# Hybrid transformer block: top-k sparse attention, gated linear attention, gated MLP

A Trainium2 kernel in Tile, and a series of changes to it. Each change is traced through the code, then its result is given.

The kernel normalises `x`, projects it through `w_in` with high and low F32R halves on the tensor engine, and scores keys with an indexer whose 256 best per row are found by bitwise threshold searches. Sparse attention over four heads and a gated linear attention (GLA) are mixed through `w_out`, then a gated MLP runs as seven block products per pair of column groups, followed by the down projection. Most SBUF tiles share tag `g` with 33 slots, beside small rings `gs`, `raw`, `h`, `whi` and `wlo`; matmul results use four `ps` and two `pw` tiles. Generators interleave the work: `main` steps the projections, and `pump` advances the background generators in `bg` at the rates in `RATE`. Data order comes from tracked dependencies between instructions, and slot order from the order of first writes within a tag.

## The inputs

The reference program's inputs, by name, type and shape:

~~~text
x: float32 [1, 1024, 1024]
c: float32 [1, 1024]
w_mod: float32 [1, 1024, 6144]
b_mod: float32 [1, 6144]
norm1_g: float32 [1, 1024]
w_in: float32 [1, 1024, 3672]
w_gate2: float32 [1, 16, 256]
b_gate2: float32 [1, 256]
att_out_g: float32 [1, 512]
gla_out_g: float32 [1, 128]
w_out: float32 [1, 1024, 1024]
norm2_g: float32 [1, 1024]
w_gate_up: float32 [1, 1024, 5632]
w_down: float32 [1, 2816, 1024]
final_g: float32 [1024]
~~~

## The kernel

This version passes the check below. Parts that the changes do not touch are left out, as marked.

~~~python
from contextlib import ExitStack, nullcontext
import concourse.bass as bass
import concourse.tile as tile
from concourse import mybir
from concourse.masks import make_identity
from concourse._compat import with_exitstack
F32 = mybir.dt.float32
F32R = mybir.dt.float32r
BF16 = mybir.dt.bfloat16
I32 = mybir.dt.int32
U8 = mybir.dt.uint8
I8 = mybir.dt.int8
AF = mybir.ActivationFunctionType
ALU = mybir.AluOpType
P = 128
L = 1024
D = 1024
NT = L // P
KC = D // P
DFF = 2816
EPS = 1e-6
TOPK = 256
ATT_H = 4
IDX_H = 8
GLA_H = 4
DK = 64
DV = 128
NEG = -3.0e38
SEL_A, SEL_D = (7, 6, 5), (4, 3, 2)
LO_POOL = (0, 1, 6, 8)
HI_POOL = (1, 3, 7, 8)
HI_DVE = (4, 5, 6, 8, 9)
TOP_POOL = (2, 3)
DECAY_POOL = (1,)
WO_POOL = (1, 3, 5, 7)
H_ACT, H_POOL = (0, 4, 7), (0, 1, 3, 4, 6)
RATE = {"ta": (0.8, 0), "td": (0.83, 2), "gla0": (1.1, 0), "gla1": (1.12, 0),
        "mods": (1.74, 0), "side": (0.41, -2)}
PRIORITY = {"td": 40, "side": 150, "mods": -40}
PROJ_FIRST = (1, 0, 1, 0, 1, 0, 1, 0)
PROJ = 0.5
X_AHEAD = 3
H_SLOTS = {3: (0,), 5: (1,), 7: (2, 3)}
WGQ_AT = 5
GQ_AT = 2
W0_AT = 3
G1_AT = 2
OFF_BIAS = 1.0e30
AHEAD = 7
X1_AT = 2
C_Q, C_K, C_V, C_QI, C_KI, C_GQ, C_GK, C_GV, C_GO, C_GL = (
    0, 512, 1024, 1536, 2048, 2120, 2376, 2632, 3144, 3656)
@with_exitstack
def hymba_block_kernel(
# ... lines 55 to 60 left out
    norm1_g: bass.AP,
    w_in: bass.AP,
    w_gate2: bass.AP,
    b_gate2: bass.AP,
# ... lines 65 to 72 left out
):
    nc = tc.nc
    x, out = x[0], out[0]
    w_mod, w_in, w_gate2 = w_mod[0], w_in[0], w_gate2[0]
    w_out, w_gate_up, w_down = w_out[0], w_gate_up[0], w_down[0]
    cst = ctx.enter_context(tc.tile_pool(name="cst", bufs=1))
    big = ctx.enter_context(tc.tile_pool(name="big", bufs=1))
    sm = ctx.enter_context(tc.tile_pool(name="sm", bufs=4))
    psp = ctx.enter_context(tc.tile_pool(name="psp", bufs=1, space=bass.MemoryType.PSUM))
    NG, NGS, NRAW, NW = 33, 4, 2, 4
    dram = ctx.enter_context(tc.tile_pool(name="dram", bufs=1, space=bass.MemoryType.DRAM))
    gla_d = dram.tile([L, 512], F32, name="gla_d")
    mod_d = dram.tile([2, D], F32, name="mod_d")
    x1_d = dram.tile([L, D], F32, name="x1_d")
    hid_d = dram.tile([DFF, L], F32, name="hid_d")
    uid = [0]
    def nm(s):
        uid[0] += 1
        return f"{s}_{uid[0]}"
    def g(shape, dt=F32, tag="g", bufs=NG):
        return big.tile(shape, dt, tag=tag, bufs=bufs, name=nm(tag))
    def gs(shape, dt=F32):
        return g(shape, dt, tag="gs", bufs=NGS)
    def ps(shape=(P, 512)):
        return psp.tile(list(shape), F32, tag="ps", bufs=4, name=nm("ps"))
    def pw(shape=(P, 1024)):
        return psp.tile(list(shape), F32, tag="pw", bufs=2, name=nm("pw"))
    def small(n=8, dt=F32, tag="sm", bufs=4):
        return sm.tile([P, n], dt, tag=tag, bufs=bufs, name=nm(tag))
    V, A, G, T, S = nc.vector, nc.scalar, nc.gpsimd, nc.tensor, nc.sync
    ident = cst.tile([P, P], F32, name="ident")
    make_identity(nc, ident)
    ones = cst.tile([P, 1], F32, name="ones")
    G.memset(ones, 1.0)
    sel = cst.tile([P, 1], F32, name="sel")
# ... lines 108 to 110 left out
    mhalf = cst.tile([P, 16], F32, name="mhalf")
    G.memset(mhalf, -0.5)
    NROW = 79
# ... lines 114 to 118 left out
    def load_x(t):
        xt = g([P, D])
        S.dma_start(xt, x[t * P:(t + 1) * P, :])
        return xt
    def load_mod1(k):
        res = []
        for j in (1, 0):
            w = g([P, KC, P])
            S.dma_start(w, w_mod[:, j * D + k * P:j * D + (k + 1) * P].rearrange("(r p) n -> p r n", p=P))
            res.append(w)
        return res
    def load_qi(i):
        w = g([P, 2, 512])
        S.dma_start(w, w_in[2 * i * P:2 * (i + 1) * P, C_QI:C_QI + 512].rearrange("(k p) n -> p k n", p=P))
        return w
    def load_packed():
        raw = g([P, 8, P], tag="raw", bufs=NRAW)
        G.memset(raw, 0.0)
        S.dma_start(raw[:, :, 0:72], w_in[:, C_KI:C_KI + 72].rearrange("(k p) n -> p k n", p=P))
        S.dma_start(raw[:, :, 96:112], w_in[:, C_GL:C_GL + 16].rearrange("(k p) n -> p k n", p=P))
        return raw
# ... lines 140 to 151 left out
    wg2 = cst.tile([48, 256], F32, name="wg2")
    wg2 = wg2[32:48, :]
    A.dma_start(wg2, w_gate2)
    colT = cst.tile([P, NROW], F32, name="colT")
# ... lines 156 to 158 left out
    cs = cst.tile([P, KC], F32, name="cs")
    A.activation(cs, colT[:, 0:8], AF.Silu)
    cs32 = cst.tile([P, KC, 32], F32, name="cs32")
    V.tensor_copy(cs32, cs[:, :, None].to_broadcast([P, KC, 32]))
    bsc1 = cst.tile([P, KC], F32, name="bsc1")
    V.tensor_scalar(bsc1, colT[:, 37:45], 1.0, None, ALU.add)
    last = [None]
    def rstd_of(ssq, n, width):
        r = small(16, tag="rs")
        G.tensor_scalar(r[:, :width], ssq[:, :width], 1.0 / n, EPS, ALU.mult, ALU.add)
        last[0] = G.tensor_tensor(r[:, :width], r[:, :width], mhalf[:, :width], ALU.pow)
        return r
# ... lines 171 to 182 left out
    def wgroup256(src, c0, lo_eng=None, hi_eng=None):
        parts = []
        for kh in range(2):
            raw = g([P, 4, 256], tag="raw", bufs=NRAW)
            S.dma_start(raw, src[kh * 512:(kh + 1) * 512, c0:c0 + 256].rearrange("(k p) n -> p k n", p=P))
            parts.append(wsplit(raw, [P, 4, 256], lo_eng, hi_eng=hi_eng))
        return lambda k, sl: (parts[k // 4][0][:, k % 4, sl], parts[k // 4][1][:, k % 4, sl])
    def wgroup128(src, c0, lo_eng=None, ring=True, hi_eng=None):
        raw = g([P, 8, 128], tag="raw", bufs=NRAW)
        S.dma_start(raw, src[:, c0:c0 + 128].rearrange("(k p) n -> p k n", p=P))
        hi, lo = wsplit(raw, [P, 8, 128], lo_eng, ring, hi_eng=hi_eng)
        return lambda k, sl: (hi[:, k, sl], lo[:, k, sl])
    def chain_T(pt, w, sl, mh, ml, mcols):
        for k in range(KC):
            wh, wl = w(k, sl)
            rh, rl = mh[k // 2][:, k % 2, mcols], ml[k // 2][:, k % 2, mcols]
            T.matmul(pt, lhsT=wh, rhs=rh, start=(k == 0), stop=False)
            T.matmul(pt, lhsT=wh, rhs=rl, start=False, stop=False)
            T.matmul(pt, lhsT=wl, rhs=rh, start=False, stop=(k == KC - 1))
    def chain_N(pt, w, sl, t):
        hf, cols = t // 4, slice((t % 4) * P, (t % 4) * P + P)
        for k in range(KC):
            wh, wl = w(k, sl)
            rh, rl = hh[hf, k // 2][:, k % 2, cols], hl[hf, k // 2][:, k % 2, cols]
            T.matmul(pt, lhsT=rh, rhs=wh, start=(k == 0), stop=False)
            T.matmul(pt, lhsT=rl, rhs=wh, start=False, stop=False)
            T.matmul(pt, lhsT=rh, rhs=wl, start=False, stop=(k == KC - 1))
    def hT(hf):
        return [hh[hf, i] for i in range(4)], [hl[hf, i] for i in range(4)]
    gg1 = cst.tile([P, KC], F32, name="gg1")
    sh1 = cst.tile([P, KC], F32, name="sh1")
    def norm1_rows(t):
        ssq = small(1, tag="ssq")
        jk = g([P, D], BF16, tag="h", bufs=4)
        A.activation(jk, xts[t], AF.Square, accum_out=ssq)
        r = rstd_of(ssq, D, 1)
        V.tensor_scalar(xts[t], xts[t], r[:, 0:1], None, ALU.mult)
    def norm1_T(hf, k):
        p = ps()
        for i in range(4):
            T.transpose(p[:, i * P:(i + 1) * P], xts[4 * hf + i][:, k * P:(k + 1) * P], ident)
        return p
# ... lines 225 to 251 left out
    def sq(h, t):
        r = slice((t % 2) * P, (t % 2) * P + P) if t < 4 else slice((t - 4) * P, (t - 3) * P)
        return SQ0[h // 4][:, h % 4, r] if t < 4 else SQ1[h // 2][:, h % 2, r]
    def packed_out(hf, pt):
        r = slice(hf * 512, hf * 512 + 512)
        A.copy(KH[0:64, r], pt[0:64, :])
        A.copy(KH[64:128, r], pt[0:64, :])
        V.tensor_tensor(KL[0:64, r], pt[0:64, :], KH[0:64, r].bitcast(F32), ALU.subtract)
        V.tensor_tensor(KL[64:128, r], pt[0:64, :], KH[0:64, r].bitcast(F32), ALU.subtract)
        A.copy(wT[:, r], pt[64:72, :])
        A.copy(glr[:, r], pt[96:112, :])
    def qidx_out(ch, hf, pt):
        a, b = 2 * ch, 2 * ch + 1
        if hf == 0:
            sa, sb = SQ0[a // 4][:, a % 4, :], SQ0[b // 4][:, b % 4, :]
        else:
            sa, sb = SQ1[ch][:, 0, :], SQ1[ch][:, 1, :]
        A.copy(sa[0:64], pt[0:64, :])
        A.copy(sb[64:128], pt[64:128, :])
        V.tensor_tensor(sa[64:128], pt[0:64, :], sa[0:64].bitcast(F32), ALU.subtract)
        V.tensor_tensor(sb[0:64], pt[64:128, :], sb[64:128].bitcast(F32), ALU.subtract)
    def proj_T_plain(w, dst, scale=None):
        for hf in range(2):
            pt = ps()
            chain_T(pt, w, slice(0, 128), *hT(hf), slice(0, 512))
            r = slice(hf * 512, hf * 512 + 512)
            if scale is None:
                A.copy(dst[:, r], pt)
            else:
                A.mul(dst[:, r], pt, scale)
            yield
    def proj_N_plain(w, dst):
        for t in range(NT):
            pt = ps()
            chain_N(pt[:, :256], w, slice(0, 256), t)
            A.copy(dst[t // 4][:, t % 4, :], pt[:, :256])
            yield
    bg = {}
    def pump():
        for name in list(bg):
            it, rate, due = bg[name]
            due += rate
            while due >= 1:
                due -= 1
                with tc.high_priority(PRIORITY[name]) if name in PRIORITY else nullcontext():
                    end = next(it, "end") == "end"
                if end:
                    del bg[name]
                    break
            else:
                bg[name] = (it, rate, due)
    def drain(name):
        if name in bg:
            for _ in bg.pop(name)[0]:
                pass
    def gate(p, w):
        drain(f"gla{p}")
        yield from gate_proj(p, w)
    def v_proj(p, w):
        vt[p] = [g([P, 4, 256]) for _ in range(2)]
        yield from proj_N_plain(w, vt[p])
    gqk, gvt, vt, qk = {}, {}, {}, {}
    def gqk_proj(p, i, w):
        gqk[p, i] = g([P, L])
        yield from proj_T_plain(w, gqk[p, i], None if i else 0.125)
    def gv_proj(p, w):
        while len(bTs) < p + 1:
            bTs.append(gla_decay(len(bTs)))
        gvt[p] = [g([P, 4, 256]) for _ in range(2)]
        if p == 0:
            bg["gla0"] = (gla_pair(0, gqk[0, 0], gqk[0, 1], gvt[0], bTs[0]), *RATE["gla0"])
        yield from proj_N_plain(w, gvt[p])
        if p == 1:
            drain("gla0")
            bg["gla1"] = (gla_pair(1, gqk[1, 0], gqk[1, 1], gvt[1], bTs[1]), *RATE["gla1"])
    def qk_proj(h, i, w):
        hi, lo = g([P, L], F32R), g([P, L], F32R)
        qk[h, i] = (hi, lo)
        for hf in range(2):
            pt = ps()
            chain_T(pt, w, slice(0, 128), *hT(hf), slice(0, 512))
            r = slice(hf * 512, hf * 512 + 512)
            A.copy(hi[:, r], pt)
            V.tensor_tensor(lo[:, r], pt, hi[:, r].bitcast(F32), ALU.subtract)
            yield
    def job_qk(h, i):
        return (lambda: wgroup128(w_in, (C_Q, C_K)[i] + h * P), lambda w: qk_proj(h, i, w))
    def low(n):
        return G if n in LO_POOL else V
    def high(n):
        return G if n in HI_POOL else V if n in HI_DVE else None
    jobs = []
    for p in range(2):
        for i in range(2):
            le, he = low(3 * p + i), high(3 * p + i)
            jobs.append((lambda p=p, i=i, le=le, he=he: wgroup128(w_in, (C_GQ, C_GK)[i] + p * P, le, hi_eng=he),
                         lambda w, p=p, i=i: gqk_proj(p, i, w)))
        le, he = low(3 * p + 2), high(3 * p + 2)
        jobs.append((lambda p=p, le=le, he=he: wgroup256(w_in, C_GV + p * 256, le, he), lambda w, p=p: gv_proj(p, w)))
    for kind, p in (("go", 0), ("v", 0), ("v", 1), ("go", 1)):
        c0, fn = (C_GO, gate) if kind == "go" else (C_V, v_proj)
        le, he = low(len(jobs)), high(len(jobs))
        jobs.append((lambda c0=c0, p=p, le=le, he=he: wgroup256(w_in, c0 + p * 256, le, he), lambda w, fn=fn, p=p: fn(p, w)))
    for h in range(ATT_H):
        for i in range(2):
            jobs.append(job_qk(h, i))
    def units(jobs, started):
        w = None
        for n, (_, go) in enumerate(jobs):
            nw = jobs[n + 1][0]() if n + 1 < len(jobs) else None
            yield from (go(w) if n else started)
            w = nw
    for t in range(4):
        norm1_rows(t)
    xT = {}
    def x_T(k):
        if k % 2 == 0:
            xT[k // 2] = gs([P, 2, 512])
        (A.copy if k % 2 else V.tensor_copy)(xT[k // 2][:, k % 2, :], norm1_T(0, k))
    for k in range(X_AHEAD):
        x_T(k)
    wpk = None
    wqi = {}
    pacc = ps()
    qacc = [pw(), pw()]
    qv = [qacc[ch // 2][:, (ch % 2) * 512:(ch % 2) * 512 + 256] for ch in range(4)]
    def idx_mm(k):
        rh, rl = hh[0, k // 2][:, k % 2, :], hl[0, k // 2][:, k % 2, :]
        for pt, (wh, wl), r in [(pacc, wpk(k), slice(0, 512))] + [
                (qv[ch], wq(k, slice(ch * P, (ch + 1) * P)), slice(256, 512)) for ch in range(4)]:
            T.matmul(pt, lhsT=wh, rhs=rh[:, r], start=(k == 0), stop=False)
            T.matmul(pt, lhsT=wh, rhs=rl[:, r], start=False, stop=False)
            T.matmul(pt, lhsT=wl, rhs=rh[:, r], start=False, stop=(k == KC - 1))
    def wq(k, sl):
        hi, lo = wqi[k // 2]
        return hi[:, k % 2, sl], lo[:, k % 2, sl]
# ... lines 388 to 409 left out
    with tc.issue_after(last[0].ins):
        dmin = cst.tile([P, P], F32, name="dmin")
# ... lines 412 to 414 left out
        bias01 = cst.tile([P, 2 * P], BF16, name="bias01")
# ... lines 416 to 419 left out
    KH = g([P, L], F32R)
    KL = g([P, L], F32R)
# ... lines 422 to 435 left out
    sc7, sc6, sc5, sc42, sc3 = [g([P, L]) for _ in range(5)]
    score = {7: sc7, 6: sc6[:, :896], 5: sc5[:, :768], 4: sc42[:, :640], 2: sc42[:, 640:1024], 3: sc3[:, :512]}
    def chunks(w):
        if w <= 512:
            return [(0, max(w, 256))]
        if w == 640:
            return [(0, 512), (512, 256)]
        return [(0, 512), (512, max(w - 512, 256))]
    def scores(t):
        W = (t + 1) * P
        acc = score[t]
        for h in range(IDX_H):
            pt = pw()
            lh = sq(h, t)
            for c0, n in chunks(W):
                T.matmul(pt[:, c0:c0 + n], lhsT=lh, rhs=KH[:, c0:c0 + n], start=True, stop=False)
                T.matmul(pt[:, c0:c0 + n], lhsT=lh, rhs=KL[:, c0:c0 + n], start=False, stop=True)
            rl = gs([P, L])
            A.activation(rl[:, :W], pt[:, :W], AF.Relu)
            wc = wcol[:, t - 2, h:h + 1]
            if h == 0:
                V.tensor_scalar(acc, rl[:, :W], wc, 0.0, ALU.mult, ALU.add)
            else:
                V.scalar_tensor_tensor(acc, rl[:, :W], wc, acc, ALU.mult, ALU.add)
        V.tensor_tensor(acc[:, t * P:], acc[:, t * P:], dmin, ALU.min)
    bias = {t: score[t].bitcast(BF16)[:, :(t + 1) * P] for t in score}
    bias[0], bias[1] = bias01[:, P:], bias01
    junk_d = cst.tile([P, 640], BF16, name="junk_d")
    top = {4: sc3[:, 512:832], 2: sc3[:, 832:1024], 3: sc5[:, 768:1024]}
    top = {t: top[t].bitcast(BF16) for t in top}
    junk_a = cst.tile([P, L], I8, name="junk_a")
    def nextbit(i):
        return 1 << (30 - i)
    def flip(i):
        return -1.0 if i == 0 else float(1 << (31 - i))
    def finish(t, thr):
        W = (t + 1) * P
        xs = score[t]
        two = gs([P, 2 * L], BF16)
        lt, eq = two[:, :W], two[:, L:L + W]
        n2 = small(2, tag="n1")
        V.tensor_scalar(lt, xs, thr, None, ALU.is_lt, ALU.add, accum_out=n2[:, 0:1])
        V.tensor_scalar(eq, xs, thr, None, ALU.is_equal, ALU.add, accum_out=n2[:, 1:2])
        run = gs([P, L])
        V.tensor_tensor(n2[:, 0:1], n2[:, 0:1], n2[:, 1:2], ALU.add)
        V.tensor_scalar(n2[:, 0:1], n2[:, 0:1], float(TOPK - W), None, ALU.add)
        V.tensor_tensor_scan(run[:, :W], eq, eq, 0.0, ALU.add, ALU.max)
        V.scalar_tensor_tensor(eq, run[:, :W], n2[:, 0:1], eq, ALU.is_gt, ALU.mult)
        V.tensor_tensor(lt, lt, eq, ALU.add)
        V.tensor_scalar(bias[t], lt, -OFF_BIAS, None, ALU.mult)
    def topk_dve(ts):
        n = len(ts)
        Z = cst.tile([P, n], I32, name="Zd")
        V.memset(Z, 0)
        for t in ts:
            hi = score[t].bitcast(BF16)[:, 1:2 * (t + 1) * P:2]
            if t in TOP_POOL:
                G.tensor_scalar(top[t], hi, 1.0, 0.0, ALU.mult, ALU.add)
            else:
                V.tensor_copy(top[t], hi)
        for i in range(32):
            acc = small(8, tag="acc")
            for j, t in enumerate(ts):
                W = (t + 1) * P
                V.tensor_scalar(junk_d[:, :W], top[t] if 0 < i < 16 else score[t],
                                Z[:, j:j + 1].bitcast(F32), -float(TOPK),
                                ALU.is_ge, ALU.add, accum_out=acc[:, j:j + 1])
            m = small(8, I32, tag="md")
            V.tensor_scalar(m[:, :n], acc[:, :n], 0.0, flip(i), ALU.is_lt, ALU.mult)
            if i < 31:
                V.scalar_tensor_tensor(Z, m[:, :n], nextbit(i), Z, ALU.bitwise_xor, ALU.bitwise_xor)
            else:
                V.tensor_tensor(Z, m[:, :n], Z, ALU.bitwise_xor)
            yield
        for j, t in enumerate(ts):
            finish(t, Z[:, j:j + 1].bitcast(F32))
            yield
    def topk_act(ts):
        n = len(ts)
        Y = cst.tile([P, n], I32, name="Ya")
        F = cst.tile([P, n], I32, name="Fa")
        need = cst.tile([P, n], F32, name="need")
        V.memset(Y.bitcast(F32), 0.0)
        V.tensor_scalar(Y, Y, -2147483648, None, ALU.bitwise_xor)
        V.tensor_copy(F.bitcast(F32), Y.bitcast(F32))
        for j, t in enumerate(ts):
            V.memset(need[:, j:j + 1], float(2 * TOPK - (t + 1) * P))
        for i in range(32):
            acc = small(8, tag="acca")
            m = small(8, I32, tag="ma")
            for j, t in enumerate(ts):
                W = (t + 1) * P
                A.activation(junk_a[:, :W], score[t], AF.Sign, bias=Y[:, j:j + 1].bitcast(F32),
                             accum_out=acc[:, j:j + 1])
            V.tensor_tensor(acc[:, :n], acc[:, :n], need, ALU.subtract)
            V.tensor_scalar(m[:, :n], acc[:, :n].bitcast(I32), 31, -1 if i == 0 else 1 << (31 - i),
                            ALU.arith_shift_right, ALU.bitwise_and)
            V.copy_predicated(F, m[:, :n], Y)
            if i < 31:
                V.scalar_tensor_tensor(Y, m[:, :n], nextbit(i), Y, ALU.bitwise_xor, ALU.bitwise_xor)
            else:
                V.tensor_tensor(Y, m[:, :n], Y, ALU.bitwise_xor)
            yield
        V.tensor_scalar(Y, Y, -2147483648, None, ALU.bitwise_xor)
        V.tensor_scalar(F, F, -2147483648, None, ALU.bitwise_xor)
        for j, t in enumerate(ts):
            W = (t + 1) * P
            a1 = small(1, tag="a1")
            V.tensor_scalar(junk_a[:, :W], score[t], F[:, j:j + 1].bitcast(F32), -float(TOPK),
                            ALU.is_ge, ALU.add, accum_out=a1)
            m = small(1, I32, tag="m1")
            V.tensor_scalar(m, a1, 0.0, None, ALU.is_ge)
            V.copy_predicated(Y[:, j:j + 1], m, F[:, j:j + 1])
            finish(t, Y[:, j:j + 1].bitcast(F32))
            yield
    sh2 = cst.tile([P, KC], F32, name="sh2")
    gg2 = cst.tile([P, KC], F32, name="gg2")
    def mods_late():
        def acc_of(m, n):
            acc = g([P, 512], tag="h", bufs=4)
            for i in range(4):
                raw = g([P, 2, 512], tag="raw", bufs=NRAW)
                S.dma_start(raw, w_mod[2 * i * P:2 * (i + 1) * P, m * D + n * 512:m * D + (n + 1) * 512]
                            .rearrange("(k p) n -> p k n", p=P))
                for j in range(2):
                    cc = cs[:, 2 * i + j:2 * i + j + 1]
                    if i == 0 and j == 0:
                        V.tensor_scalar(acc, raw[:, j, :], cc, None, ALU.mult)
                    else:
                        V.scalar_tensor_tensor(acc, raw[:, j, :], cc, acc, ALU.mult, ALU.add)
                yield
            return acc
        def summed(m, n, acc):
            pt = ps()
            if m in (2, 5):
                T.matmul(pt[0:1, :], lhsT=ones[:, 0:1], rhs=acc, start=True, stop=True)
                row = g([1, 512], tag="h", bufs=4)
                A.copy(row, pt[0:1, :])
                S.dma_start(mod_d[m // 4:m // 4 + 1, n * 512:(n + 1) * 512], row)
                return
            for q in range(4):
                T.matmul(pt[:, q:q + 1], lhsT=acc[:, q * P:(q + 1) * P], rhs=ones[:, 0:1], start=True, stop=True)
            cols = slice(n * 4, n * 4 + 4)
            bcol = colT[:, 29 + 8 * m + n * 4:29 + 8 * m + n * 4 + 4]
            if m == 3:
                V.tensor_tensor(sh2[:, cols], pt[:, :4], bcol, ALU.add)
            else:
                V.tensor_tensor(gg2[:, cols], pt[:, :4], bcol, ALU.add)
                V.scalar_tensor_tensor(gg2[:, cols], gg2[:, cols], 1.0, colT[:, 16 + n * 4:20 + n * 4],
                                       ALU.add, ALU.mult)
        last = None
        for m in (2, 3, 4, 5):
            for n in range(2):
                acc = yield from acc_of(m, n)
                if last is not None:
                    summed(*last)
                last = (m, n, acc)
        yield
        summed(*last)
    def mod_bcast(i, b_off):
        dst, bb = g([P, D]), gs([P, D])
        S.dma_start(dst, mod_d[i:i + 1, :].to_broadcast([P, D]))
        S.dma_start(bb, b_mod[0:1, b_off:b_off + D].to_broadcast([P, D]))
        V.tensor_tensor(dst, dst, bb, ALU.add)
        return dst
    gla_o = {}
    hsel = cst.tile([P, 2], F32, name="hsel")
# ... lines 603 to 606 left out
    ssq_g = cst.tile([P, 2, 16], F32, name="ssq_g")
    def gla_decay(p):
        bT = g([P, L])
        la = gs([P, L])
        pz = pw()
        for hf in range(2):
            r = slice(hf * 512, hf * 512 + 512)
            T.matmul(pz[:, r], lhsT=wg2[:, p * P:(p + 1) * P], rhs=glr[:, r], start=True, stop=True)
        bg = colT[:, 77 + p:78 + p]
        V.tensor_scalar(bT, pz, bg, 0.0, ALU.add, ALU.min)
        A.activation(la, pz, AF.Abs, bias=bg)
        A.activation(la, la, AF.Exp, scale=-1.0)
        A.activation(la, la, AF.Ln, bias=1.0)
        (G if p in DECAY_POOL else V).tensor_tensor(la, bT, la, ALU.subtract)
# ... lines 621 to 624 left out
    def gla_pair(p, gq, gk, gv, bT):
        AT = [g([P, 8, P]) for _ in range(2)]
# ... lines 627 to 629 left out
        def prep(lv, s):
            NB = L // (2 * s)
            E = gs([P, L])
# ... lines 633 to 659 left out
        for lv, s in enumerate(LEVELS):
            E = prep(lv, s)
# ... lines 662 to 740 left out
    wcol = cst.tile([P, 6, 8], F32, name="wcol")
    def wcols(t0, t1):
        pwc = ps()
        n = (t1 - t0) * 8
        for t in range(t0, t1):
            T.transpose(pwc[:, (t - t0) * 8:(t - t0 + 1) * 8], wT[:, t * P:(t + 1) * P], ident[:8, :8])
        V.tensor_scalar(wcol[:, t0 - 2:t1 - 2, :], pwc[:, :n].rearrange("p (a b) -> p a b", b=8),
                        idx_scale, None, ALU.mult)
# ... lines 749 to 753 left out
    LEVELS = (64, 32, 16, 8, 4, 2, 1)
    lmask = {}
    with tc.issue_after(last[0].ins):
        for s in LEVELS:
# ... lines 758 to 764 left out
            m = cst.tile([P, nb, s], U8, name=f"lmask{s}")
# ... lines 766 to 770 left out
    for ch in range(4):
        pt = ps()
        chain_T(pt, wq, slice(ch * P, (ch + 1) * P), *hT(1), slice(0, 512))
        qidx_out(ch, 1, pt)
    wcols(4, 8)
    qz = [[g([P, 4, 2, 64], tag="h", bufs=4) for _ in range(2)] for _ in range(2)]
    for i in range(4):
        G.memset(qz[i // 2][i % 2], 0.0)
    main = units(jobs, gq0)
    for t in range(4, 8):
        scores(t)
    bg["ta"] = (topk_act(SEL_A), *RATE["ta"])
    bg["td"] = (topk_dve(SEL_D), *RATE["td"])
    while len(qk) < 2:
        next(main)
        pump()
    next(main)
    for name in list(bg):
        drain(name)
    att_scale = 128 ** -0.5
    att = {}
    def att_scores(h, t):
        (qh, ql), (kh, kl) = qk[h, 0], qk[h, 1]
        W = (t + 1) * P
        r = slice(t * P, (t + 1) * P)
        pt = pw()
        for c0, n in chunks(W):
            cc = slice(c0, c0 + n)
            T.matmul(pt[:, cc], lhsT=qh[:, r], rhs=kh[:, cc], start=True, stop=False)
            T.matmul(pt[:, cc], lhsT=qh[:, r], rhs=kl[:, cc], start=False, stop=False)
            T.matmul(pt[:, cc], lhsT=ql[:, r], rhs=kh[:, cc], start=False, stop=True)
        sb = gs([P, L])
        mx = small(1, tag="mx")
        V.tensor_tensor_reduce(sb[:, :W], pt[:, :W], bias[t], 1.0, NEG, ALU.add, ALU.max, mx)
        V.tensor_scalar(mx, mx, -att_scale, None, ALU.mult)
        z = small(1, tag="z")
        A.activation(sb[:, :W], sb[:, :W], AF.Exp, bias=mx, scale=att_scale, accum_out=z)
        return sb, z
    def att_trans(t, sb):
        pT = gs([P, NT, P])
        for j0 in range(0, t + 1, 4):
            nj = min(4, t + 1 - j0)
            pp = ps()
            for j in range(nj):
                T.transpose(pp[:, j * P:(j + 1) * P], sb[:, (j0 + j) * P:(j0 + j + 1) * P], ident)
            (V.tensor_copy if j0 else A.copy)(pT[:, j0:j0 + nj, :],
                                              pp[:, :nj * P].rearrange("p (a b) -> p a b", b=P))
        return pT
    def att_values(h, t, pT, z):
        po = ps()
        hv = slice((h % 2) * P, (h % 2) * P + P)
        for j in range(t + 1):
            T.matmul(po[:, :P], lhsT=pT[:, j, :], rhs=vt[h // 2][j // 4][:, j % 4, hv],
                     start=(j == 0), stop=(j == t))
        V.reciprocal(z, z)
        V.tensor_scalar(att[h // 2][t // 4][:, t % 4, hv], po[:, :P], z, None, ALU.mult)
    woh, wol = {}, {}
    def wout_chunk(k):
        raw = g([P, D], tag="raw", bufs=NRAW)
        S.dma_start(raw, w_out[k * P:(k + 1) * P, :])
        gc = colT[:, 24 + k:25 + k] if k < 4 else colT[:, 28:29]
        if k >= 4:
            woh[k], wol[k] = g([P, D], F32R), g([P, D], F32R)
        else:
            woh[k], wol[k] = [g([P, D], F32R, tag=tg, bufs=NW) for tg in ("whi", "wlo")]
        if k in WO_POOL:
            G.tensor_tensor(raw, raw, g1b, ALU.mult)
            A.activation(woh[k], raw, AF.Copy, scale=gc)
            V.scalar_tensor_tensor(wol[k], raw, gc, woh[k].bitcast(F32), ALU.mult, ALU.subtract)
        else:
            V.scalar_tensor_tensor(raw, raw, gc, g1b, ALU.mult, ALU.mult)
            A.copy(woh[k], raw)
            V.tensor_tensor(wol[k], raw, woh[k].bitcast(F32), ALU.subtract)
    def att_norm(t):
        s2 = small(2, tag="s2")
        jk = gs([P, D], BF16)
        for p in range(2):
            A.activation(jk[:, p * 256:p * 256 + 256], att[p][t // 4][:, t % 4, :], AF.Square,
                         accum_out=s2[:, p:p + 1])
        V.tensor_tensor(s2[:, 0:1], s2[:, 0:1], s2[:, 1:2], ALU.add)
        r = rstd_of(s2, 512, 1)
# ... lines 852 to 855 left out
    def att_step(new):
        if new is not None:
            stage1.append((*new, *att_scores(*new)))
        if len(stage1) > 1 or new is None and stage1:
            h, t, sb, z = stage1.pop(0)
            stage2.append((h, t, att_trans(t, sb), z))
        if len(stage2) > 1 or new is None and not stage1 and stage2:
            h, t, pT, z = stage2.pop(0)
            att_values(h, t, pT, z)
            if h == ATT_H - 1:
                att_norm(t)
    x1 = {}
    def mix_pre(src):
        pp = ps()
        for j in range(4):
            T.transpose(pp[:, j * P:(j + 1) * P], src[j], ident)
        mh = g([P, 4, P], F32R, tag="h", bufs=4)
        ml = g([P, 4, P], F32R, tag="h", bufs=4)
        p3 = pp.rearrange("p (a b) -> p a b", b=P)
        A.copy(mh, p3)
        V.tensor_tensor(ml, p3, mh.bitcast(F32), ALU.subtract)
        return mh, ml
    def mix_mm(t, hf, mh, ml):
        po = pw()
        for n in range(2):
            cc = slice(n * 512, n * 512 + 512)
            for j in range(4):
                k = 4 * hf + j
                T.matmul(po[:, cc], lhsT=mh[:, j, :], rhs=woh[k][:, cc], start=(j == 0), stop=False)
                T.matmul(po[:, cc], lhsT=ml[:, j, :], rhs=woh[k][:, cc], start=False, stop=False)
                T.matmul(po[:, cc], lhsT=mh[:, j, :], rhs=wol[k][:, cc], start=False, stop=(j == 3))
        V.tensor_tensor(x1[t], x1[t], po, ALU.add)
    def gla_pre(t):
        x1[t] = load_x(t)
        go = g([P, 512])
        S.dma_start(go, gla_d[t * P:(t + 1) * P, :])
        return mix_pre([go[:, h * P:(h + 1) * P] for h in range(4)])
    def att_pre(t):
        return mix_pre([att[h // 2][t // 4][:, t % 4, (h % 2) * P:(h % 2) * P + P] for h in range(4)])
    def side():
        nxt = gla_pre(0)
        for t in range(NT):
            cur, nxt = nxt, gla_pre(t + 1) if t + 1 < NT else None
            mix_mm(t, 1, *cur)
            if t % 2:
                wout_chunk(t // 2)
            yield
    bg["mods"] = (mods_late(), *RATE["mods"])
    proj = 0
    for h in range(ATT_H):
        if h % 2 == 0:
            att[h // 2] = [g([P, 4, 256]) for _ in range(2)]
        if h == G1_AT:
            g1b = mod_bcast(0, 2 * D)
        if h == 3:
            for _ in main:
                pass
            drain("mods")
            for k in range(4, 8):
                wout_chunk(k)
            bg["side"] = (side(), *RATE["side"])
        for t in range(NT):
            att_step((h, t))
            proj += PROJ if h else PROJ_FIRST[t]
            while proj >= 1:
                proj -= 1
                next(main, None)
            pump()
    while stage1 or stage2:
        att_step(None)
        pump()
    drain("side")
    B = {n: [None, None] for n in ("11", "21", "22", "t1", "t2", "t3", "t4")}
    vv = {}
    def norm2(t):
        ssq = small(1, tag="ssq")
        jk = gs([P, D], BF16)
        A.activation(jk, x1[t], AF.Square, accum_out=ssq)
        r = rstd_of(ssq, D, 1)
        xn = gs([P, D])
        G.tensor_scalar(xn, x1[t], r[:, 0:1], 0.0, ALU.mult, ALU.add)
        S.dma_start(x1_d[t * P:(t + 1) * P, :], x1[t])
        return xn
    def bsplit(name, q, src, cols, sub):
        if B[name][q] is None:
            B[name][q] = (g([P, 2, 512], F32R), g([P, 2, 512], F32R))
        hi, lo = (b[:, :, cols] for b in B[name][q])
        A.copy(hi, src)
        sub.tensor_tensor(lo, src, hi.bitcast(F32), ALU.subtract)
    def norm2_T(u, q):
        m, kh, qq = u // 2, q // 2, q % 2
        pp = ps()
        for i in range(2):
            for j in range(2):
# ... lines 950 to 961 left out
    def row_sums(names, qq, cols):
        v11, v21, v12, v22 = (vv[key][:, :, cols] for key in ((0, 0, qq), (1, 0, qq), (0, 1, qq), (1, 1, qq)))
        for name in names:
            dst, a, b = {"t1": (v11, v12, v11), "t3": (v12, v22, v12), "22": (v22, None, None),
                         "t2": (v22, v22, v11), "t4": (v21, v21, v22)}[name]
            if a is not None:
                V.tensor_tensor(dst, a, b, ALU.subtract)
            bsplit(name, qq, dst, cols, V)
    PRODUCTS = (("a11", "11"), ("s1", "t1"), ("s3", "t3"), ("s2", "t2"), ("a12", "21"), ("a22", "t4"), ("s4", "22"))
    BANK = (0, 2, 3, 1, 0, 3, 2)
    NF = DFF // 256
    class Pair:
        def __init__(self, c0, n):
            self.c0, self.n, self.raw, self.sums = c0, n, None, {}
# ... lines 976 to 987 left out
        def a(self, i, j):
            return self.raw[j][:, :, i * P:(i + 1) * P]
        def sum(self, name):
            E = V if self.n == 0 else G
# ... lines 992 to 1001 left out
    uid_w = [0]
    def wop(pair, k, tag=None):
        name = PRODUCTS[k][0]
        if pair.raw is None:
            pair.load("g" if pair.n == NF - 1 and pair.c0 >= DFF else "raw")
        if name in ("s1", "s3"):
            pair.sum(name)
        src = pair.a(int(name[1]) - 1, int(name[2]) - 1) if name[0] == "a" else pair.sums[name]
        if tag == "g":
            w = g([P, 2, 4, P], F32R)
        else:
            uid_w[0] += 1
            w = g([P, 2, 4, P], F32R, tag=("whi", "wlo")[uid_w[0] % 2], bufs=NW)
        A.copy(w[:, 0], src)
        V.tensor_tensor(w[:, 1], src, w[:, 0].bitcast(F32), ALU.subtract)
        return w
    def product(pt, w, k):
        b, more = B[PRODUCTS[k][1]], k > 3
        for kk in range(4):
            rh, rl = (x[:, kk % 2, :] for x in b[kk // 2])
            T.matmul(pt, lhsT=w[:, 0, kk, :], rhs=rh, start=(not more and kk == 0), stop=False, skip_group_check=more)
            T.matmul(pt, lhsT=w[:, 0, kk, :], rhs=rl, start=False, stop=False, skip_group_check=more)
            T.matmul(pt, lhsT=w[:, 1, kk, :], rhs=rh, start=False, stop=(kk == 3), skip_group_check=more)
    def half():
        return g([P, 512], tag="h", bufs=4)
    C0, C1 = slice(0, 512), slice(512, 1024)
    class Side:
        def __init__(self, n, up, sg):
            self.pair, self.up, self.sg = Pair((DFF if up else 0) + n * 256, n), up, sg
            self.bank = [None] * 4
        def banks(self, i):
            if self.bank[i] is None and self.up:
                p = pw()
                self.bank[i // 2 * 2:i // 2 * 2 + 2] = [p[:, C0], p[:, C1]]
            elif self.bank[i] is None:
                self.bank[i] = ps()
            return self.bank[i]
        def put(self, i, m, src):
            dst = self.sg[i][:, (C0, C1)[m]]
            if not self.up:
                A.activation(dst, src, AF.Silu)
            elif (i, m) == (0, 0):
                V.tensor_tensor(dst, dst, src, ALU.mult)
            else:
                G.tensor_tensor(dst, dst, src, ALU.mult)
        def run(self, k, w):
            product(self.banks(BANK[k]), w, k)
            a, b, c, d = self.bank
            if k == 0:
                self.u2 = half()
                A.copy(self.u2, a)
            elif k == 3:
                V.tensor_tensor(self.u2, self.u2, b, ALU.add)
                u3 = half()
                V.tensor_tensor(u3, self.u2, d, ALU.add)
                V.tensor_tensor(u3, u3, c, ALU.add)
                self.put(1, 1, u3)
            elif k == 4:
                self.put(0, 0, a)
            elif k == 5:
                c21 = half()
                V.tensor_tensor(c21, self.u2, d, ALU.add)
                self.put(1, 0, c21)
            elif k == 6:
                V.tensor_tensor(self.u2, self.u2, c, ALU.add)
                self.put(0, 1, self.u2)
    sides, order = [], []
    for n in range(NF):
        two = [Side(n, False, None), Side(n, True, None)]
        sides.append(two)
        if n == 0:
            order += [(s, k) for k in (1, 2, 3, 5, 6) for s in two]
        elif n == NF - 1:
            order += [(s, k) for k in range(7) for s in two]
        else:
            order += [(s, k) for s in two for k in range(7)]
    ready, todo = [], list(order)
    def prepare(tag=None):
        if todo:
            s, k = todo.pop(0)
            ready.append(wop(s.pair, k, tag))
    def first_ops(s):
        raw = g([P, 8, P], tag="raw", bufs=NRAW)
        S.dma_start(raw, w_gate_up[:, s.pair.c0:s.pair.c0 + P].rearrange("(k p) n -> p k n", p=P))
        for j in range(2):
            w = g([P, 2, 4, P], F32R)
            A.copy(w[:, 0], raw[:, 4 * j:4 * j + 4, :])
            V.tensor_tensor(w[:, 1], raw[:, 4 * j:4 * j + 4, :], w[:, 0].bitcast(F32), ALU.subtract)
            first[s, 4 * j] = w
# ... lines 1091 to 1093 left out
    for t in range(NT):
# ... lines 1095 to 1103 left out
        if t == 6:
            row_sums(("t1", "t3", "22", "t2", "t4"), 0, slice(0, 256))
    sides[0][0].pair.load()
    sides[0][1].pair.load("ring")
    sg = [g([P, L]) for _ in range(2)]
    for x in sides[0]:
# ... lines 1110 to 1118 left out
        norm2_T(3, 2 + n)
    for name in ("t3", "22", "t2", "t4"):
        for _ in range(2):
            prepare()
        for qq, cols in late:
            row_sums((name,), qq, cols)
    for s, k in order:
        if k == 0 and not s.up:
            sg = [g([P, L]) for _ in range(2)]
            for x in sides[s.pair.n]:
                x.sg = sg
        w = ready.pop(0)
        while len(ready) < AHEAD and todo:
            prepare()
        s.run(k, w)
        if k == 6 and s.up:
            for i in range(2):
                r0 = s.pair.n * 256 + i * P
                S.dma_start(hid_d[r0:r0 + P, :], s.sg[i])
    g2b = mod_bcast(1, 5 * D)
    fin, acc = {}, {}
    def split_tile(raw, tags):
        hi, lo = (g([P, D], F32R) if tag == "g" else g([P, D], F32R, tag=tag, bufs=NW) for tag in tags)
        A.copy(hi, raw)
        V.tensor_tensor(lo, raw, hi.bitcast(F32), ALU.subtract)
        return hi, lo
    def down_op(n, f):
        raw = g([P, D], tag="raw", bufs=NRAW)
        S.dma_start(raw, w_down[f * P:(f + 1) * P, :])
        G.tensor_tensor(raw, raw, g2b, ALU.mult)
        rawh = gs([P, L])
        S.dma_start(rawh, hid_d[f * P:(f + 1) * P, :])
        hid = split_tile(rawh, ("g", "g"))
        return hid, split_tile(raw, ("whi", "wlo") if n % 2 else ("g", "g"))
    def finish_rows(t, rr, w):
        for c in range(0, D, w):
            cc = slice(c, c + w)
            V.scalar_tensor_tensor(acc[t][:, cc], acc[t][:, cc], rr[:, 0:1], fin["g"][:, cc], ALU.mult, ALU.mult)
            S.dma_start(out[t * P:(t + 1) * P, cc], acc[t][:, cc])
    groups = [range(0, 2)] + [range(f, f + 4) for f in range(2, DFF // P, 4)]
    NDG = len(groups)
# ... lines 1160 to 1210 left out
_INS = ['x', 'c', 'w_mod', 'b_mod', 'norm1_g', 'w_in', 'w_gate2', 'b_gate2', 'att_out_g', 'gla_out_g',
        'w_out', 'norm2_g', 'w_gate_up', 'w_down', 'final_g']
_OUTS = [((1, 1024, 1024), 'float32')]
def kernel(**inputs):
# ... lines 1215 to 1221 left out
    for name in _INS:
        a = _np.ascontiguousarray(inputs[name])
        arrays[f"in_{name}_dram"] = a
        args.append(nc.dram_tensor(f"in_{name}_dram", a.shape, _mybir.dt.from_np(a.dtype), kind="ExternalInput").ap())
    for i, (shape, dtype) in enumerate(_OUTS):
        dt = _mybir.dt.from_np(_np.dtype(dtype))
        args.append(nc.dram_tensor(f"out_{i}_dram", shape, dt, kind="ExternalOutput").ap())
# ... lines 1229 to 1234 left out
~~~

## The check

Each version is built for the chip and then run in the instruction-level simulator with its race detector on. The run must end, and the outputs must be finite and agree with the reference within bounds. A version can fail by a data race (a PSUM bank conflict among them), a semaphore race, a deadlock, NaN or inf, wrong values, a read of memory that it has not written, or a refusal by the build. The simulator fills memory that was never written with NaN and refuses most reads of bytes that still belong to an earlier tile. Tile gives a tile its slot at its first write; tiles of one tag take their slots in the order in which the code first writes them, while other ready work may be reordered; a deadlock over slots is found when the kernel is built.

## Change 1, to the kernel above

~~~diff
--- before.py
+++ after.py
@@ -781,10 +781,8 @@
         scores(t)
     bg["ta"] = (topk_act(SEL_A), *RATE["ta"])
     bg["td"] = (topk_dve(SEL_D), *RATE["td"])
-    while len(qk) < 2:
-        next(main)
+    for _ in main:
         pump()
-    next(main)
     for name in list(bg):
         drain(name)
     att_scale = 128 ** -0.5
@@ -801,10 +799,9 @@
             T.matmul(pt[:, cc], lhsT=ql[:, r], rhs=kh[:, cc], start=False, stop=True)
         sb = gs([P, L])
         mx = small(1, tag="mx")
-        V.tensor_tensor_reduce(sb[:, :W], pt[:, :W], bias[t], 1.0, NEG, ALU.add, ALU.max, mx)
-        V.tensor_scalar(mx, mx, -att_scale, None, ALU.mult)
+        V.tensor_tensor_reduce(sb[:, :W], pt[:, :W], bias[t], -att_scale, -NEG, ALU.add, ALU.min, mx)
         z = small(1, tag="z")
-        A.activation(sb[:, :W], sb[:, :W], AF.Exp, bias=mx, scale=att_scale, accum_out=z)
+        A.activation(sb[:, :W], sb[:, :W], AF.Exp, bias=mx, scale=-1.0, accum_out=z)
         return sb, z
     def att_trans(t, sb):
         pT = gs([P, NT, P])
~~~

The change runs all of `main` with `pump()` before attention starts, and folds `-att_scale` into `tensor_tensor_reduce` with `ALU.min`, so the `Exp` uses `scale=-1.0`. Two things are to be checked: whether the `g` slots can hold every head's `qk` tiles beside the tiles live until attention, and whether `sb` and `mx` give the same exponent as before.

Run to its end, `main` executes all eight `job_qk` jobs, and each `qk_proj` writes two `g` tiles that `att_scores` reads. `bias[t]` is a view of `score[t]`, so five score tiles live into attention, as do four `vt` tiles. `hh` and `hl` are sixteen 4 KiB tiles, read until `qk_proj(3, 1)`; the printed tags of `big` take 196 KiB of the 208 KiB that the Trainium skill's SBUF page gives, so the sixteen sit in `g`. With heads 0 and 1, 16 + 5 + 4 + 8 = 33 = `NG`.

`A.copy(hi[:, r], pt)` for `qk[2, 0]` needs a 34th slot. The `pt` tiles of head 2 hold all four `ps` slots, so head 3's chains cannot start and `hh`, `hl` stay. Head 0's first `pp` stands behind them in `ps`, so `pT` is unwritten; the third `sb` stands behind `pT` in `gs`, and steps (0, 2) and (0, 3) fill `pw`. No `qk`, `vt` or score tile is released: the circle is closed.

The fold holds: the minimum of negated scaled scores is the former `mx`, and `scale=-1.0` restores the exponent. The build stops in a deadlock.

Verdict: it deadlocks.

Result: the version deadlocked.

~~~text
DeadlockException: Deadlock detected!
Tile g_687_4445 (needed by I-4472, InstTensorCopy from kernel.py::334) is waiting for a slot of tag 'g' of pool 'big' (bufs=33); all of that tag's slots are held by g_123_695, g_124_696, g_131_742, g_132_743, g_137_762, g_138_763, g_143_782, g_144_783, g_147_795, g_148_796, g_149_797, g_150_798, g_151_799, g_17_128, g_18_129, g_24_140, g_25_141, g_31_152, g_32_153, g_33_154, g_34_155, g_596_3450, g_597_3451, g_632_3742, g_633_3743, g_659_4197, g_660_4198, g_666_4259, g_667_4260, g_673_4321, g_674_4322, g_680_4383, g_681_4384.
Tile raw_773_4876 (needed by I-4877, InstDMACopy from kernel.py::558) is waiting for a slot of tag 'raw' of pool 'big' (bufs=2); all of that tag's slots are held by raw_763_4837, raw_764_4841.
[cut]
~~~

## Change 2, to the kernel above

This one passes the check and is taken as given; a later change starts from it.

~~~diff
--- before.py
+++ after.py
@@ -35,16 +35,15 @@
 WO_POOL = (1, 3, 5, 7)
 H_ACT, H_POOL = (0, 4, 7), (0, 1, 3, 4, 6)
 RATE = {"ta": (0.8, 0), "td": (0.83, 2), "gla0": (1.1, 0), "gla1": (1.12, 0),
-        "mods": (1.74, 0), "side": (0.41, -2)}
+        "mods": (1.2, 0), "side": (0.38, -1)}
 PRIORITY = {"td": 40, "side": 150, "mods": -40}
-PROJ_FIRST = (1, 0, 1, 0, 1, 0, 1, 0)
-PROJ = 0.5
+PARK_AT = (3, 4, 6, 8, 11, 13)
+QK_AT = 3
 X_AHEAD = 3
 H_SLOTS = {3: (0,), 5: (1,), 7: (2, 3)}
 WGQ_AT = 5
 GQ_AT = 2
 W0_AT = 3
-G1_AT = 2
 OFF_BIAS = 1.0e30
 AHEAD = 7
 X1_AT = 2
@@ -85,6 +84,7 @@
     mod_d = dram.tile([2, D], F32, name="mod_d")
     x1_d = dram.tile([L, D], F32, name="x1_d")
     hid_d = dram.tile([DFF, L], F32, name="hid_d")
+    qk_d = dram.tile([6, P, L], F32, name="qk_d")
     uid = [0]
     def nm(s):
         uid[0] += 1
@@ -334,6 +334,18 @@
             A.copy(hi[:, r], pt)
             V.tensor_tensor(lo[:, r], pt, hi[:, r].bitcast(F32), ALU.subtract)
             yield
+    def qk_park(h, i, w):
+        st = g([P, L])
+        yield from proj_T_plain(w, st)
+        S.dma_start(qk_d[2 * (h - 1) + i], st)
+    def qk_load(h):
+        for i in range(2):
+            raw = g([P, L], tag="raw", bufs=NRAW)
+            S.dma_start(raw, qk_d[2 * (h - 1) + i])
+            hi, lo = g([P, L], F32R), g([P, L], F32R)
+            A.copy(hi, raw)
+            V.tensor_tensor(lo, raw, hi.bitcast(F32), ALU.subtract)
+            qk[h, i] = (hi, lo)
     def job_qk(h, i):
         return (lambda: wgroup128(w_in, (C_Q, C_K)[i] + h * P), lambda w: qk_proj(h, i, w))
     def low(n):
@@ -352,9 +364,11 @@
         c0, fn = (C_GO, gate) if kind == "go" else (C_V, v_proj)
         le, he = low(len(jobs)), high(len(jobs))
         jobs.append((lambda c0=c0, p=p, le=le, he=he: wgroup256(w_in, c0 + p * 256, le, he), lambda w, fn=fn, p=p: fn(p, w)))
-    for h in range(ATT_H):
-        for i in range(2):
-            jobs.append(job_qk(h, i))
+    parked = [(lambda h=h, i=i: wgroup128(w_in, (C_Q, C_K)[i] + h * P), lambda w, h=h, i=i: qk_park(h, i, w))
+              for h in range(1, ATT_H) for i in range(2)]
+    for at, job in zip(PARK_AT, parked):
+        jobs.insert(at, job)
+    jobs += [job_qk(0, i) for i in range(2)]
     def units(jobs, started):
         w = None
         for n, (_, go) in enumerate(jobs):
@@ -458,9 +472,14 @@
             else:
                 V.scalar_tensor_tensor(acc, rl[:, :W], wc, acc, ALU.mult, ALU.add)
         V.tensor_tensor(acc[:, t * P:], acc[:, t * P:], dmin, ALU.min)
-    bias = {t: score[t].bitcast(BF16)[:, :(t + 1) * P] for t in score}
-    bias[0], bias[1] = bias01[:, P:], bias01
     junk_d = cst.tile([P, 640], BF16, name="junk_d")
+    bias = {0: bias01[:, P:], 1: bias01, 2: junk_d[:, :384]}
+    def bias_tiles(ts):
+        both = g([P, 2 * L], BF16)
+        at = 0
+        for t in ts:
+            bias[t] = both[:, at:at + (t + 1) * P]
+            at += (t + 1) * P
     top = {4: sc3[:, 512:832], 2: sc3[:, 832:1024], 3: sc5[:, 768:1024]}
     top = {t: top[t].bitcast(BF16) for t in top}
     junk_a = cst.tile([P, L], I8, name="junk_a")
@@ -507,6 +526,7 @@
             else:
                 V.tensor_tensor(Z, m[:, :n], Z, ALU.bitwise_xor)
             yield
+        bias_tiles((5, 4, 3))
         for j, t in enumerate(ts):
             finish(t, Z[:, j:j + 1].bitcast(F32))
             yield
@@ -536,6 +556,7 @@
             else:
                 V.tensor_tensor(Y, m[:, :n], Y, ALU.bitwise_xor)
             yield
+        bias_tiles((7, 6))
         V.tensor_scalar(Y, Y, -2147483648, None, ALU.bitwise_xor)
         V.tensor_scalar(F, F, -2147483648, None, ALU.bitwise_xor)
         for j, t in enumerate(ts):
@@ -550,9 +571,9 @@
             yield
     sh2 = cst.tile([P, KC], F32, name="sh2")
     gg2 = cst.tile([P, KC], F32, name="gg2")
-    def mods_late():
+    def mods_late(ms):
         def acc_of(m, n):
-            acc = g([P, 512], tag="h", bufs=4)
+            acc = g([P, 512])
             for i in range(4):
                 raw = g([P, 2, 512], tag="raw", bufs=NRAW)
                 S.dma_start(raw, w_mod[2 * i * P:2 * (i + 1) * P, m * D + n * 512:m * D + (n + 1) * 512]
@@ -569,7 +590,7 @@
             pt = ps()
             if m in (2, 5):
                 T.matmul(pt[0:1, :], lhsT=ones[:, 0:1], rhs=acc, start=True, stop=True)
-                row = g([1, 512], tag="h", bufs=4)
+                row = g([1, 512])
                 A.copy(row, pt[0:1, :])
                 S.dma_start(mod_d[m // 4:m // 4 + 1, n * 512:(n + 1) * 512], row)
                 return
@@ -823,7 +844,7 @@
             T.matmul(po[:, :P], lhsT=pT[:, j, :], rhs=vt[h // 2][j // 4][:, j % 4, hv],
                      start=(j == 0), stop=(j == t))
         V.reciprocal(z, z)
-        V.tensor_scalar(att[h // 2][t // 4][:, t % 4, hv], po[:, :P], z, None, ALU.mult)
+        A.activation(att[h // 2][t // 4][:, t % 4, hv], po[:, :P], AF.Copy, scale=z[:, 0:1])
     woh, wol = {}, {}
     def wout_chunk(k):
         raw = g([P, D], tag="raw", bufs=NRAW)
@@ -900,31 +921,27 @@
             if t % 2:
                 wout_chunk(t // 2)
             yield
-    bg["mods"] = (mods_late(), *RATE["mods"])
-    proj = 0
+    bg["mods"] = (mods_late((2,)), *RATE["mods"])
     for h in range(ATT_H):
         if h % 2 == 0:
             att[h // 2] = [g([P, 4, 256]) for _ in range(2)]
-        if h == G1_AT:
+        if h == 1:
+            drain("mods")
             g1b = mod_bcast(0, 2 * D)
-        if h == 3:
-            for _ in main:
-                pass
-            drain("mods")
             for k in range(4, 8):
                 wout_chunk(k)
             bg["side"] = (side(), *RATE["side"])
+            bg["mods"] = (mods_late((3, 4)), *RATE["mods"])
         for t in range(NT):
             att_step((h, t))
-            proj += PROJ if h else PROJ_FIRST[t]
-            while proj >= 1:
-                proj -= 1
-                next(main, None)
+            if t == QK_AT and h + 1 < ATT_H:
+                qk_load(h + 1)
             pump()
     while stage1 or stage2:
         att_step(None)
         pump()
     drain("side")
+    drain("mods")
     B = {n: [None, None] for n in ("11", "21", "22", "t1", "t2", "t3", "t4")}
     vv = {}
     def norm2(t):
@@ -1122,7 +1139,10 @@
             prepare()
         for qq, cols in late:
             row_sums((name,), qq, cols)
+    mod5 = mods_late((5,))
     for s, k in order:
+        if k == 2 and s.pair.n >= 2:
+            next(mod5, None)
         if k == 0 and not s.up:
             sg = [g([P, L]) for _ in range(2)]
             for x in sides[s.pair.n]:
@@ -1135,6 +1155,8 @@
             for i in range(2):
                 r0 = s.pair.n * 256 + i * P
                 S.dma_start(hid_d[r0:r0 + P, :], s.sg[i])
+    for _ in mod5:
+        pass
     g2b = mod_bcast(1, 5 * D)
     fin, acc = {}, {}
     def split_tile(raw, tags):
~~~

## Change 3, on top of change 2

~~~diff
--- before.py
+++ after.py
@@ -604,15 +604,11 @@
                 V.tensor_tensor(gg2[:, cols], pt[:, :4], bcol, ALU.add)
                 V.scalar_tensor_tensor(gg2[:, cols], gg2[:, cols], 1.0, colT[:, 16 + n * 4:20 + n * 4],
                                        ALU.add, ALU.mult)
-        last = None
-        for m in (2, 3, 4, 5):
+        for m in ms:
             for n in range(2):
                 acc = yield from acc_of(m, n)
-                if last is not None:
-                    summed(*last)
-                last = (m, n, acc)
-        yield
-        summed(*last)
+                yield
+                summed(m, n, acc)
     def mod_bcast(i, b_off):
         dst, bb = g([P, D]), gs([P, D])
         S.dma_start(dst, mod_d[i:i + 1, :].to_broadcast([P, D]))
@@ -802,10 +798,8 @@
         scores(t)
     bg["ta"] = (topk_act(SEL_A), *RATE["ta"])
     bg["td"] = (topk_dve(SEL_D), *RATE["td"])
-    while len(qk) < 2:
-        next(main)
+    for _ in main:
         pump()
-    next(main)
     for name in list(bg):
         drain(name)
     att_scale = 128 ** -0.5
@@ -822,10 +816,9 @@
             T.matmul(pt[:, cc], lhsT=ql[:, r], rhs=kh[:, cc], start=False, stop=True)
         sb = gs([P, L])
         mx = small(1, tag="mx")
-        V.tensor_tensor_reduce(sb[:, :W], pt[:, :W], bias[t], 1.0, NEG, ALU.add, ALU.max, mx)
-        V.tensor_scalar(mx, mx, -att_scale, None, ALU.mult)
+        V.tensor_tensor_reduce(sb[:, :W], pt[:, :W], bias[t], -att_scale, -NEG, ALU.add, ALU.min, mx)
         z = small(1, tag="z")
-        A.activation(sb[:, :W], sb[:, :W], AF.Exp, bias=mx, scale=att_scale, accum_out=z)
+        A.activation(sb[:, :W], sb[:, :W], AF.Exp, bias=mx, scale=-1.0, accum_out=z)
         return sb, z
     def att_trans(t, sb):
         pT = gs([P, NT, P])
~~~

The change makes `mods_late` loop over `ms` and call `summed` after each accumulation, runs `main` to its end before attention, and folds `-att_scale` into a minimum reduction. Two things are to be checked: whether the three `mods_late` calls together write `mod_d`, `sh2` and `gg2` before each is read, and whether `sb` and `mx` give `Exp` its earlier argument.

The calls now take `ms` as (2,), (3, 4) and (5,). m = 2 writes both halves of `mod_d` row 0 and is drained at `h == 1`, directly before `mod_bcast(0, 2 * D)`. m = 3 and 4 write columns 0–3 and 4–7 of `sh2` and `gg2`; `drain("mods")` after `drain("side")` ends them before the `norm2` stage. m = 5 writes row 1 and needs eleven calls of `next`: four loads, a `yield` and a `summed` for each n. The MLP loop offers eighteen, and `for _ in mod5` closes any remainder before `mod_bcast(1, 5 * D)`. All four parts stand before their readers.

`for _ in main` ends with head 0's four `qk` tiles, since heads 1–3 went to `qk_d`. `sb` becomes `-att_scale` times (`pt` + `bias[t]`), and `mx`, its minimum, is `-att_scale` times the old maximum. The start `-NEG` is 3.0e38, and entries masked by `OFF_BIAS` lie near 8.8e28, so neither wins. The Trainium skill's page "ScalarE: Activation LUTs" gives func(scale · in + bias): `-sb + mx` equals the former argument.

Verdict: it passes the check.

Result: the version passed the check.

## Change 4, on top of change 3

~~~diff
--- before.py
+++ after.py
@@ -35,7 +35,7 @@
 WO_POOL = (1, 3, 5, 7)
 H_ACT, H_POOL = (0, 4, 7), (0, 1, 3, 4, 6)
 RATE = {"ta": (0.8, 0), "td": (0.83, 2), "gla0": (1.1, 0), "gla1": (1.12, 0),
-        "mods": (1.2, 0), "side": (0.38, -1)}
+        "mod2": (0.2, 0), "mods": (0.8, 0), "side": (0.28, -1)}
 PRIORITY = {"td": 40, "side": 150, "mods": -40}
 PARK_AT = (3, 4, 6, 8, 11, 13)
 QK_AT = 3
@@ -573,7 +573,7 @@
     gg2 = cst.tile([P, KC], F32, name="gg2")
     def mods_late(ms):
         def acc_of(m, n):
-            acc = g([P, 512])
+            acc = g([P, 512], tag="h", bufs=4)
             for i in range(4):
                 raw = g([P, 2, 512], tag="raw", bufs=NRAW)
                 S.dma_start(raw, w_mod[2 * i * P:2 * (i + 1) * P, m * D + n * 512:m * D + (n + 1) * 512]
@@ -590,7 +590,7 @@
             pt = ps()
             if m in (2, 5):
                 T.matmul(pt[0:1, :], lhsT=ones[:, 0:1], rhs=acc, start=True, stop=True)
-                row = g([1, 512])
+                row = g([1, 512], tag="h", bufs=4)
                 A.copy(row, pt[0:1, :])
                 S.dma_start(mod_d[m // 4:m // 4 + 1, n * 512:(n + 1) * 512], row)
                 return
@@ -604,11 +604,15 @@
                 V.tensor_tensor(gg2[:, cols], pt[:, :4], bcol, ALU.add)
                 V.scalar_tensor_tensor(gg2[:, cols], gg2[:, cols], 1.0, colT[:, 16 + n * 4:20 + n * 4],
                                        ALU.add, ALU.mult)
+        last = None
         for m in ms:
             for n in range(2):
                 acc = yield from acc_of(m, n)
-                yield
-                summed(m, n, acc)
+                if last is not None:
+                    summed(*last)
+                last = (m, n, acc)
+        yield
+        summed(*last)
     def mod_bcast(i, b_off):
         dst, bb = g([P, D]), gs([P, D])
         S.dma_start(dst, mod_d[i:i + 1, :].to_broadcast([P, D]))
@@ -798,6 +802,7 @@
         scores(t)
     bg["ta"] = (topk_act(SEL_A), *RATE["ta"])
     bg["td"] = (topk_dve(SEL_D), *RATE["td"])
+    bg["mod2"] = (mods_late((2,)), *RATE["mod2"])
     for _ in main:
         pump()
     for name in list(bg):
~~~

The change moves `acc` and `row` of `mods_late` to tag `h`, delays `summed` by one accumulation, and adds a `mod2` run beside the top-k searches. Two things are to be checked: whether `acc` can get an `h` slot beside `qz` without holding `raw` slots that `main` needs, and whether both `mods_late((2,))` runs leave `mod_d` right for `mod_bcast`.

The four `qz` tiles are zeroed before `main` is created and take all four `h` slots. They stay while the GLA pairs run; the second pair is started only at the end of `gv_proj(1, ...)`. `mod2` gains 0.2 per pump. At pump 5 it loads a `raw` whose `V.tensor_scalar` must first-write `acc` in `h`; at pump 10 it loads a second `raw` that is added to that same `acc`. Both `raw` slots (`NRAW` = 2) now wait for an `h` slot.

Pump 10 falls within `gv_proj(0, ...)`, since the two jobs before it give two to four steps (`gq0` may already be under way) and it gives eight. Job 3 has its weights, but on starting it `units` calls `wgroup128` for job 4, whose `S.dma_start(raw, ...)` is the third `raw`. It waits for `raw`, `raw` for `acc`, `acc` for `qz`, `qz` for the second GLA pair, and that pair for `gqk[1, i]` and `gvt[1]`, whose weights queue behind job 4 in `raw`. None of these can move.

Both `mods_late((2,))` runs write equal halves of `mod_d` row 0 before `mod_bcast`, so that place holds; the slots do not.

Verdict: it deadlocks.

Result: the version deadlocked.

~~~text
DeadlockException: Deadlock detected!
Tile h_315_1651 (needed by I-1654, InstTensorScalarPtr from kernel.py::584) is waiting for a slot of tag 'h' of pool 'big' (bufs=4); all of that tag's slots are held by h_205_1130, h_206_1131, h_207_1132, h_208_1133.
Tile raw_355_2016 (needed by I-2017, InstDMACopy from kernel.py::192) is waiting for a slot of tag 'raw' of pool 'big' (bufs=2); all of that tag's slots are held by raw_316_1652, raw_347_1939.
If the tiles on a line above must be live at the same time, raise bufs= for their tag or give some of them another tag.
  line 1249, in kernel: with _tile.TileContext(nc) as tc:
~~~

## Change 5, to the kernel above

~~~diff
--- before.py
+++ after.py
@@ -1028,14 +1028,12 @@
     class Side:
         def __init__(self, n, up, sg):
             self.pair, self.up, self.sg = Pair((DFF if up else 0) + n * 256, n), up, sg
-            self.bank = [None] * 4
-        def banks(self, i):
-            if self.bank[i] is None and self.up:
-                p = pw()
-                self.bank[i // 2 * 2:i // 2 * 2 + 2] = [p[:, C0], p[:, C1]]
-            elif self.bank[i] is None:
-                self.bank[i] = ps()
-            return self.bank[i]
+        def banks(self):
+            if self.up:
+                p, q = pw(), pw()
+                self.bank = [p[:, C0], p[:, C1], q[:, C0], q[:, C1]]
+            else:
+                self.bank = [ps() for _ in range(4)]
         def put(self, i, m, src):
             dst = self.sg[i][:, (C0, C1)[m]]
             if not self.up:
@@ -1045,8 +1043,10 @@
             else:
                 G.tensor_tensor(dst, dst, src, ALU.mult)
         def run(self, k, w):
-            product(self.banks(BANK[k]), w, k)
+            if k == 0:
+                self.banks()
             a, b, c, d = self.bank
+            product(self.bank[BANK[k]], w, k)
             if k == 0:
                 self.u2 = half()
                 A.copy(self.u2, a)
~~~

The change makes `Side.banks` create all four accumulator banks at once, called from `run` when `k == 0`, in place of creating each on demand. Two things are to be checked: whether every `Side`, including those of the first pair, has `self.bank` set before any use of it, and whether `ps` and `pw` tiles still get their slots in an order that can proceed.

`run` calls `self.banks()` when `k == 0`, and only then is `self.bank` assigned. For n ≥ 1 both forms of `order` give each `Side` its k = 0 first. For n = 0 the list holds k in (1, 2, 3, 5, 6) alone. Its k = 3 branch reads `self.u2`, which in the printed code only the `k == 0` branch of `run` sets, and the loop body issues no k = 0 for this pair; `run(0, ...)` therefore precedes the loop, for both sides. `first[s, 4 * j]` holds exactly the k = 0 and k = 4 operands. Every use of `self.bank` follows its assignment.

Creating four tiles together takes no slot, since a slot is given at the first write. The first writes still follow `BANK`: indices 0, 2, 3, 1 for k = 0 to 3. A gate side thus uses four `ps` tiles, all of the tag, entering in the order of its products; an up side uses two `pw` tiles, the one with banks 0 and 1 at k = 0 and the one with 2 and 3 at k = 1. Each bank is last read at k = 4, 3, 6 and 5, by additions or a `put` that need no bank of the next side, so slots return and the next side proceeds.

Verdict: it passes the check.

Result: the version passed the check.

## Change 6, on top of change 3

~~~diff
--- before.py
+++ after.py
@@ -798,8 +798,10 @@
         scores(t)
     bg["ta"] = (topk_act(SEL_A), *RATE["ta"])
     bg["td"] = (topk_dve(SEL_D), *RATE["td"])
-    for _ in main:
+    while len(qk) < 2:
+        next(main)
         pump()
+    next(main)
     for name in list(bg):
         drain(name)
     att_scale = 128 ** -0.5
@@ -816,9 +818,10 @@
             T.matmul(pt[:, cc], lhsT=ql[:, r], rhs=kh[:, cc], start=False, stop=True)
         sb = gs([P, L])
         mx = small(1, tag="mx")
-        V.tensor_tensor_reduce(sb[:, :W], pt[:, :W], bias[t], -att_scale, -NEG, ALU.add, ALU.min, mx)
+        V.tensor_tensor_reduce(sb[:, :W], pt[:, :W], bias[t], 1.0, NEG, ALU.add, ALU.max, mx)
+        V.tensor_scalar(mx, mx, -att_scale, None, ALU.mult)
         z = small(1, tag="z")
-        A.activation(sb[:, :W], sb[:, :W], AF.Exp, bias=mx, scale=-1.0, accum_out=z)
+        A.activation(sb[:, :W], sb[:, :W], AF.Exp, bias=mx, scale=att_scale, accum_out=z)
         return sb, z
     def att_trans(t, sb):
         pT = gs([P, NT, P])
~~~

The change restores the `while len(qk) < 2` loop plus one `next(main)` before attention, and the maximum reduction with a separate `-att_scale` multiply. Two things are to be checked: whether every step of `main`, including the `qk_d` stores and both halves of `qk[0, 1]`, has been issued before attention, and whether `mx` and `scale=att_scale` give `Exp` the right argument.

`PARK_AT` puts the six `qk_park` jobs at indices 3, 4, 6, 8, 11 and 13 of eighteen; `job_qk(0, 0)` and `job_qk(0, 1)` are 16 and 17. A `qk_park` yields twice inside `proj_T_plain` and issues its `S.dma_start` into `qk_d` when resumed, in the call that also starts the next job, so the last store goes out with job 14. `qk_proj(0, 1)` enters `qk[0, 1]` and emits columns 0–511 before its first yield. There `len(qk)` is 2 and the loop ends; the extra `next(main)` emits columns 512–1023. After that yield `main` has only returns left, so nothing is missing when attention starts.

With scale 1.0, start `NEG` and `ALU.max`, `sb` is `pt` + `bias[t]` and `mx` its row maximum. `V.tensor_scalar` then turns `mx` into `-att_scale` times that maximum. The Trainium skill's VectorE page says program order alone does not make such a same-engine read safe; the tracked dependency through `mx` supplies the wait, and the one before `Exp`. `att_scale * sb + mx` is `att_scale` times the distance from the maximum, at most 0, and entries masked by `OFF_BIAS`, near -8.8e28, give 0.

Verdict: it passes the check.

Result: the version passed the check.
